# A change to a kernel

A Trainium2 kernel in raw Bass. Each change is traced through the code before it is run; then its result is given, and at the end why.

## The inputs

From the reference program:

~~~python
D_MODEL = 1024
BATCH = 1
SEQ = 256
DEPTH = 2
N_MEM = 256
HEAD_DIM = 64
MEM_HEADS = 4
MEM_WIDTH = MEM_HEADS * HEAD_DIM
MAIN_WIDTH = D_MODEL - MEM_WIDTH
GLA_HEADS = 4
GLA_DV = MAIN_WIDTH // GLA_HEADS
GLA_DK = GLA_DV // 2
GLA_LOWRANK = 16
GLA_TAU = 16.0
GLA_CHUNK = 64
SWA_HEADS = MAIN_WIDTH // HEAD_DIM
SWA_KV_HEADS = 4
WINDOW = 128
ROPE_DIM = HEAD_DIM // 4
ROPE_THETA = 500000.0
D_FF = 2816
N_EXPERTS = 8
TOP_K = 2
D_FF_EXPERT = 3584
EPS = 1e-6
N_LAYERS_A = (DEPTH + 1) // 2
N_LAYERS_B = DEPTH // 2
W_IN_A = 2 * GLA_HEADS * GLA_DK + MAIN_WIDTH + GLA_LOWRANK + MAIN_WIDTH + MEM_WIDTH
W_IN_B = SWA_HEADS * HEAD_DIM + 2 * SWA_KV_HEADS * HEAD_DIM + MEM_WIDTH
kernel_name = "hybrid_gla_swa_sink_memxattn_moe"
_drawn_inputs = setup_inputs
def setup_inputs(seed: int = 0) -> dict:
    key = jax.random.key(seed)
    ks = jax.random.split(key, 20)
    f32 = jnp.float32
    def w(k, shape, fan_in):
        return jax.random.normal(k, shape, f32) * (fan_in ** -0.5)
    def gain(k, shape):
        return 1.0 + 0.05 * jax.random.normal(k, shape, f32)
    x = jax.random.normal(ks[0], (BATCH, SEQ, D_MODEL), f32)
    mem = jax.random.normal(ks[1], (BATCH, N_MEM, D_MODEL), f32)
    offsets = jax.random.randint(ks[2], (BATCH, 1), 0, 4096, dtype=jnp.int32)
    positions = offsets + jnp.arange(SEQ, dtype=jnp.int32)[None, :]
    return {
        "x": x,
        "mem": mem,
        "positions": positions,
        "mix_norm": gain(ks[3], (DEPTH, D_MODEL)),
        "w_in_a": w(ks[4], (N_LAYERS_A, D_MODEL, W_IN_A), D_MODEL),
        "gla_gate_w": w(ks[5], (N_LAYERS_A, GLA_LOWRANK, GLA_HEADS * GLA_DK), GLA_LOWRANK),
        "gla_gate_b": 2.0 + 0.1 * jax.random.normal(ks[6], (N_LAYERS_A, GLA_HEADS * GLA_DK), f32),
        "gla_out_norm": gain(ks[7], (N_LAYERS_A, GLA_DV)),
        "w_in_b": w(ks[8], (N_LAYERS_B, D_MODEL, W_IN_B), D_MODEL),
        "swa_sinks": 0.5 * jax.random.normal(ks[9], (N_LAYERS_B, SWA_HEADS), f32),
        "mem_norm": gain(ks[10], (DEPTH, D_MODEL)),
        "w_mem_kv": w(ks[11], (DEPTH, D_MODEL, 2 * MEM_WIDTH), D_MODEL),
        "w_out": w(ks[12], (DEPTH, D_MODEL, D_MODEL), D_MODEL),
        "ffn_norm": gain(ks[13], (DEPTH, D_MODEL)),
        "ffn_w_gate_up": w(ks[14], (N_LAYERS_A, D_MODEL, 2 * D_FF), D_MODEL),
        "ffn_w_down": w(ks[15], (N_LAYERS_A, D_FF, D_MODEL), D_FF),
        "router_w": w(ks[16], (N_LAYERS_B, D_MODEL, N_EXPERTS), D_MODEL),
        "exp_w_gate_up": w(ks[17], (N_LAYERS_B, N_EXPERTS, D_MODEL, 2 * D_FF_EXPERT), D_MODEL),
        "exp_w_down": w(ks[18], (N_LAYERS_B, N_EXPERTS, D_FF_EXPERT, D_MODEL), D_FF_EXPERT),
        "final_norm": gain(ks[19], (D_MODEL,)),
    }
def setup_inputs(seed=0):
    import zlib
    import numpy as np
    out = dict(_drawn_inputs(seed))
    spreads = {}
    factors = {'swa_sinks': 4.684, 'mem_norm': 4.273}
    for name, (base, spread) in spreads.items():
        noise = np.random.default_rng([zlib.crc32(name.encode()), seed]).standard_normal(out[name].shape)
        drawn = base * np.exp(spread * noise) if base else spread * noise
        out[name] = __import__('jax').numpy.asarray(drawn.astype(out[name].dtype))
    for name, factor in factors.items():
        out[name] = (out[name] * factor).astype(out[name].dtype)
    return out
~~~

## The kernel

This version passes the check below. Parts that the changes do not touch are left out, as marked.

~~~python
import math
from contextlib import ExitStack
import numpy as np
import concourse.bass as bass
import concourse.mybir as mybir
F32 = mybir.dt.float32
F32R = mybir.dt.float32r
I32 = mybir.dt.int32
U32 = mybir.dt.uint32
ALU = mybir.AluOpType
ACT = mybir.ActivationFunctionType
AX = mybir.AxisListType
P = 128
D = 1024
KT = D // P
TOK = 256
TB = TOK // P
HD = 64
MEM_W = 256
MAIN_W = D - MEM_W
GH, GDV, GDK, LOWRANK = 4, 192, 96, 16
GQK = GH * GDK
GLA_TAU, GLA_CHUNK = 16.0, 64
WINDOW = 128
SH, SKV = 12, 4
# ... lines 26 to 36 left out
RAW, SPLIT = 3, 6
UNIT = 2048
A_V, A_GLR, A_R, A_QM = 2 * GQK, 2 * GQK + MAIN_W, 2 * GQK + MAIN_W + LOWRANK, 2 * GQK + 2 * MAIN_W + LOWRANK
B_QK = (SH + SKV) * HD
U_A0, U_KV0, U_A1, U_A2, U_KV1, U_A3, U_A4, U_AQM = 0, 2, 4, 6, 8, 10, 12, 14
# ... lines 42 to 48 stand in the diff
Q_PAIRS = [(0, 3), (1, 4), (2, 5), (6, 9), (7, 10), (8, 11)]
Q_ORDER = [h for pair in Q_PAIRS for h in pair]
GROUP = 4
GLA_KV = [(1, 2), (3, 4), (0, 5)]
GLA_O = [(1, 2), (3, 4)]
# ... lines 54 to 56 left out
def build(nc, x_in, mem_in, positions, mix_norm, w_in_a, gla_gate_w, gla_gate_b, gla_out_norm, w_in_b,
          swa_sinks, mem_norm, w_mem_kv, w_out, ffn_norm, ffn_w_gate_up, ffn_w_down, router_w,
          exp_w_gate_up, exp_w_down, final_norm, out):
    ctx = ExitStack()
    with ctx:
# ... lines 62 to 75 left out
        hT = [sb("hT_hi", [P, KT, TOK], F32R), sb("hT_lo", [P, KT, TOK], F32R)]
        mT_at = place[0]
        mT = [sb("mT_hi", [P, KT, TOK], F32R), sb("mT_lo", [P, KT, TOK], F32R)]
        kmT = [sb(f"mem_kT{l}", [P, 2, TOK]) for l in range(2)]
        vm = [sb(f"mem_v{l}", [P, TB, MEM_W]) for l in range(2)]
        qmT_at = place[0]
        qmT = sb("mem_qT", [P, 2, TOK])
# ... lines 83 to 87 left out
        before = sb("before_matrix", [P, P])
# ... lines 89 to 96 left out
        router_raw = sb("router_raw", [P, KT, NE])
# ... lines 98 to 103 left out
        small = sb("small", [P, 64])
# ... lines 105 to 108 left out
        xT = sb_at("xT", [P, KT, TOK], F32, hT_at)
# ... lines 110 to 116 left out
        attn = sb_at("gla_attn", [P, TB, GH, P], F32, E1)
        la = sb_at("gla_log_alpha", [P, TB, GQK], F32, mT_at + 8192 + 3072)
        abs_g = sb_at("gla_abs_gate", [P, TB, GQK], F32, E1)
        ln_g = sb_at("gla_ln_gate", [P, TB, GQK], F32, E1 + 3072)
        state = [sb_at(f"gla_state{i}", [GDK, GH, GDV], F32, mT_at + a) for i, a in enumerate((0, 3072, 8192))]
        mp = sb_at("mem_probs", [P, TB, 2, 2, TOK], F32, mT_at)
        mpT = sb_at("mem_probsT", [P, 2, 2, TB, TOK], F32, hT_at + 8192)
        o_squares = sb_at("gla_squares", [P, GH, GDV], F32, hT_at + 8192)
        qdT = sb_at("gla_qT", [GDK, TB, GH, P], F32, hT_at)
        kdT = sb_at("gla_kT", [GDK, TB, GH, P], F32, hT_at + 4096)
# ... lines 127 to 130 left out
        qk = sb_at("swa_qk", [P, TB, SH + SKV, HD], F32, E0)
        v_sb = vm[0]
        S = sb_at("swa_scores", [P, SH, 3 * P], F32, E0 + 8192)
        rope = [sb_at(f"rope{i}", [P, TB, SH + SKV, ROPE_HALF], F32, E0 + 8192 + i * 1024) for i in range(4)]
        qkT = sb_at("swa_qkT", [P, KT, TOK], F32, hT_at)
# ... lines 136 to 142 left out
        e_aT = [hT[h][:, 0:4, P:TOK] for h in range(2)]
# ... lines 144 to 147 left out
        o_sb = z[:, :, 0:MAIN_W].rearrange("p t (h v) -> p t h v", h=GH)
        bank = [ctx.enter_context(nc.psum_tensor(f"bank{i}", [P, 512], F32)) for i in range(8)]
# ... lines 150 to 154 left out
        weights_hi, weights_lo, weights_used = sem("weights_hi"), sem("weights_lo"), sem("weights_used")
# ... lines 156 to 164 left out
        proj_act, proj_dve = sem("proj_act"), sem("proj_dve")
        mscore, mmax, mprob, mnorm = sem("mem_scores"), sem("mem_max"), sem("mem_probs"), sem("mem_norm")
# ... lines 167 to 170 left out
        cum_done, gexp = sem("cum_done"), sem("gla_exps")
        decay_done, decay_ready = sem("decay_done"), sem("decay_ready")
# ... lines 173 to 201 left out
        def tiles(ap, k0, nk, c0, w):
            return ap[k0 * P:(k0 + nk) * P, c0:c0 + w].rearrange("(k p) c -> p k c", p=P)
        wa, wb, wo = w_in_a[0], w_in_b[0], [w_out[0], w_out[1]]
        wgu, wdn = ffn_w_gate_up[0], ffn_w_down[0]
        halves = lambda ap, c0, w: [tiles(ap, 0, 4, c0, w), tiles(ap, 4, 4, c0, w)]
        units = halves(wa, 1536, 512) + halves(w_mem_kv[0], 0, 512)
        units += halves(wa, 0, 512) + halves(wa, 512, 512) + halves(w_mem_kv[1], 0, 512)
        units += halves(wa, 1024, 512) + halves(wa, 2048, A_QM - 2048)
        units += [tiles(wa, 0, 8, A_QM, MEM_W)]
        units += [tiles(wo[0], 2 * p, 2, 0, D) for p in OUT_PAIRS]
# ... lines 212 to 218 stand in the diff
            return buf[:, 0:nk * w].rearrange("p (k c) -> p k c", k=nk)
        def halves_of(words):
            return [slice(0, words // 2), slice(words // 2, words)]
        def size(n):
            return 4 * (A_QM - 2048) if U_A4 <= n < U_AQM else UNIT
        def qk_pieces(t, half, b):
            src = b[:].rearrange("p (h d) -> p h d", d=HD)
# ... lines 226 to 231 left out
        def _(sp):
            for i, g in enumerate((mix_norm, mem_norm, ffn_norm)):
# ... lines 234 to 255 left out
            load(U_B0 - 1, U_B0 - 1, wdn[F_DENSE - F_STEP:F_DENSE, :].rearrange("(k p) c -> p k c", p=P))
            for i, src in enumerate(tail):
                load(U_B0 + i, U_B0 + i, src)
# ... lines 259 to 287 left out
            def then(ins):
                count[0] += 1
                ins.then_inc(pool_chain, 1)
                pool.wait_ge(pool_chain, count[0])
# ... lines 292 to 331 left out
        def _(pe):
            mm = nc.tensor.matmul
            tr = nc.tensor.transpose
            def passes(psum, st, mv, first, last):
                mm(psum, st[0], mv[0], start=first, stop=False)
                mm(psum, st[1], mv[0], start=False, stop=False)
                return mm(psum, st[0], mv[1], start=False, stop=last)
# ... lines 339 to 351 left out
            def project(n, k0, nk, w, st, banks, first, last, c0=0, cw=None):
                u = unit(n, nk, w)
                cw = w if cw is None else cw
                for k in range(nk):
                    for t in range(TB):
                        s = [a[:, k0 + k, t * P:(t + 1) * P] for a in st]
                        ins = passes(bank[banks[t]][:, 0:cw], s, [a[:, k, c0:c0 + cw] for a in u],
                                     first and k == 0, last and k == nk - 1)
                return ins
            def chunk(n, w, banks, turns=None):
                for i in range(2):
                    if turns is not None:
                        pe.wait_ge(turned_lo, turns + 2 * i + 2)
                    project(n + i, 4 * i, 4, w, hT, banks, i == 0, i == 1).then_inc(weights_used, 1)
            def mem_kv(n, banks):
                for h in range(2):
                    u = unit(n + h, 4, 512)
                    for k in range(4):
# ... lines 370 to 374 left out
                        for t in range(TB):
                            ins = passes(bank[banks[2 + t]][:, 0:MEM_W], [a[:, t * P:(t + 1) * P] for a in mem_k],
                                         [a[:, k, MEM_W:2 * MEM_W] for a in u], first, last)
                    ins.then_inc(weights_used, 1)
            def mem_query(n, banks):
                u = unit(n, KT, MEM_W)
                for i in range(2):
                    for k in range(KT):
                        ins = passes(bank[banks[i]][:, 0:TOK], [a[:, k, i * P:(i + 1) * P] for a in u],
                                     [a[:, k, :] for a in hT], k == 0, k == KT - 1)
                ins.then_inc(weights_used, 1)
            def mem_scores():
                for t in range(TB):
                    for par in range(2):
                        for i in range(2):
                            r = slice(par * HD, (par + 1) * HD)
                            ins = mm(bank[1 + 2 * t + par][:, i * TOK:(i + 1) * TOK],
                                     qmT[r, i, t * P:(t + 1) * P], kmT[layer[0]][r, i, :], start=True, stop=True)
                    ins.then_inc(mscore, 1)
            def mem_turn():
                for t in range(TB):
                    pe.wait_ge(mnorm, 2 * layer[0] + t + 1)
                    for par in range(2):
                        b = bank[1 + 2 * t + par]
                        for i in range(2):
                            for mb in range(TB):
                                c = (2 * i + mb) * P
                                ins = tr(b[:, c:c + P], mp[:, t, par, i, mb * P:(mb + 1) * P], ident[:])
                        ins.then_inc(mturn, 1)
            def mem_outputs(b):
                pe.wait_ge(mturned_a, 2 * layer[0] + 2)
                pe.wait_ge(mturned_d, 2 * layer[0] + 2)
                for par in range(2):
                    for i in range(2):
                        for mb in range(TB):
                            h = 2 * i + par
                            ins = mm(bank[b][par * HD:(par + 1) * HD, i * TOK:(i + 1) * TOK],
                                     vm[layer[0]][:, mb, h * HD:(h + 1) * HD], mpT[:, par, i, mb, :],
                                     start=(mb == 0), stop=(mb == TB - 1))
                ins.then_inc(mout, 1)
            def seed(banks):
                for t in range(TB):
                    for h in range(2):
                        mm(bank[banks[2 * t + h]][:], ident[:], x[:, t, h * 512:(h + 1) * 512], start=True, stop=False)
# ... lines 419 to 426 left out
            def start_out(n):
                seed(OUT_BANKS)
                pe.wait_ge(mout_lo, layer[0] + 1)
                rows_product(unit(n, 2, D), 6, mT, OUT_BANKS, False).then_inc(weights_used, 1)
            def finish_out(n):
                for pair in range(3):
                    pe.wait_ge(mainT_lo, 3 * layer[0] + pair + 1)
                    ins = rows_product(unit(n + 1 + pair, 2, D), 2 * pair, mT, OUT_BANKS, pair == 2)
                    ins.then_inc(weights_used, 1)
# ... lines 436 to 443 left out
            project(U_A0, 0, 4, 512, hT, (0, 1), True, False).then_inc(weights_used, 1)
# ... lines 445 to 447 left out
            project(U_A0 + 1, 4, 4, 512, hT, (0, 1), False, True).then_inc(weights_used, 1)
# ... lines 449 to 453 left out
            pe.wait_ge(proj_act, 1)
            pe.wait_ge(proj_dve, 1)
# ... lines 456 to 461 left out
            pe.wait_ge(proj_act, 2)
            pe.wait_ge(proj_dve, 2)
            pe.wait_ge(params_loaded, 16 * 6)
            for t in range(TB):
                ins = mm(bank[2 + t][:, 0:GQK], glrT[:, t * P:(t + 1) * P], gate_w[:], start=True, stop=True)
# ... lines 467 to 469 left out
            pe.wait_ge(proj_act, 3)
            pe.wait_ge(proj_dve, 3)
# ... lines 472 to 475 left out
            for t in range(TB):
                pe.wait_ge(la_ready, t + 1)
                for i, m in enumerate((cum_m, rem_m)):
                    ins = mm(bank[4 + 2 * t + i][:, 0:GQK], m[:], la[:, t, :], start=True, stop=True)
                ins.then_inc(cum_done, 1)
            chunk(U_A4, A_QM - 2048, (2, 3))
            pe.wait_ge(proj_act, 4)
            pe.wait_ge(proj_dve, 4)
# ... lines 484 to 505 stand in the diff
                    ins.then_inc(gturn, 1)
            mem_turn()
            for t in range(TB):
                pe.wait_ge(gturned_q, t + 1)
                pe.wait_ge(gturned_k, t + 1)
                for h in range(GH):
                    ins = mm(bank[5 + t][:, h * P:(h + 1) * P], kdT[:, t, h, :], qdT[:, t, h, :], start=True, stop=True)
                ins.then_inc(gattn, 1)
            mem_outputs(7)
            for c in range(3):
# ... lines 516 to 518 left out
                for h in range(GH):
                    ins = mm(bank[GLA_KV[c][h // 2]][0:GDK, (h % 2) * GDV:(h % 2 + 1) * GDV],
                             ex[2][r, t, h * GDK:(h + 1) * GDK], z[r, t, A_V + h * GDV:A_V + (h + 1) * GDV],
                             start=True, stop=True)
                ins.then_inc(gkv, 1)
            for t in range(TB):
                pe.wait_ge(gattn_ready, t + 1)
                pe.wait_ge(gstate, 2 * t + 1)
                for h in range(GH):
                    o = bank[GLA_O[t][h // 2]][:, (h % 2) * GDV:(h % 2 + 1) * GDV]
                    ins = mm(o, attn[:, t, h, :], z[:, t, A_V + h * GDV:A_V + (h + 1) * GDV],
                             start=True, stop=False, skip_group_check=True)
                    for c in (1,) if t == 0 else (2, 3):
                        r = slice(c % 2 * GLA_CHUNK, (c % 2 + 1) * GLA_CHUNK)
                        ins = mm(o[r, :], qdT[:, t, h, r], state[c - 1][:, h, :], start=False, stop=True,
# ... lines 534 to 551 left out
            def gate_up(n, par, m, turns=None):
                for i in range(2):
                    u = unit(n + i, KT, F_STEP, m)
                    for f in range(2):
                        for k in range(KT):
                            if turns is not None and i == 0 and f == 0 and k % 2 == 0:
                                pe.wait_ge(turned_lo, turns + k // 2 + 1)
                            ins = passes(bank[4 + 2 * par + i][:, f * TOK:(f + 1) * TOK],
                                         [a[:, k, f * P:(f + 1) * P] for a in u], [a[:, k, :] for a in hT],
                                         k == 0, k == KT - 1)
                    ins.then_inc(weights_used, 1)
            def ffn_down(n, par, m, last=False):
                rows_product(unit(n, 2, D, m), 0, f_aT[par], FFN_BANKS, last).then_inc(weights_used, 1)
# ... lines 565 to 571 left out
                    ffn_down(U_FFN + 4 + 3 * s, (j0 - 1) % 2, i)
            pe.wait_ge(f_lo, F_STEPS)
            ffn_down(U_B0 - 1, 0, 0, True)
            to_T(x, 4)
            chunk(U_B0, 512, (0, 1), 16)
# ... lines 577 to 591 stand in the diff
                        src = qk[:, t, 2 * j:2 * j + 2, :].rearrange("p h d -> p (h d)")
                        ins = tr(bank[(5, 6, 7, 0)[b]][:, i * TOK + t * P:i * TOK + (t + 1) * P], src, ident[:])
                ins.then_inc(sturn, 1)
            mem_turn()
            pe.wait_ge(sturned_a, 2)
            pe.wait_ge(sturned_d, 2)
            for j in range(6):
# ... lines 599 to 602 left out
                for par in range(2):
                    r = slice(par * HD, (par + 1) * HD)
                    q, k = qkT[r, j, :], qkT[r, 6 + j // 3, :]
                    b = bank[(5, 6, 7, 0)[2 * (j % 2) + par]]
                    mm(b[:, 0:P], q[:, 0:P], k[:, 0:P], start=True, stop=True)
                    ins = mm(b[:, P:3 * P], q[:, P:TOK], k[:, 0:TOK], start=True, stop=True)
                    ins.then_inc(sscore, 1)
            pe.wait_ge(sscaled, SH)
            start_out(U_OUT1)
            for n in range(SH + 1):
# ... lines 613 to 620 left out
                if n > 0:
# ... lines 622 to 625 left out
                    kv = slice(h // 3 * HD, (h // 3 + 1) * HD)
                    o = bank[SWA_O[h // 4]][(h % 2) * HD:(h % 2 + 1) * HD, :]
                    c = h // 2 % 2 * TOK
                    mm(o[:, c:c + P], v_sb[:, 0, kv], spT[m % 4][:, 0:P], start=True, stop=True)
                    mm(o[:, c + P:c + TOK], v_sb[:, 0, kv], spT[m % 4][:, P:2 * P], start=True, stop=False)
                    ins = mm(o[:, c + P:c + TOK], v_sb[:, 1, kv], spT[m % 4][:, 2 * P:3 * P], start=False, stop=True)
                    ins.then_inc(sout, 1)
            finish_out(U_OUT1)
            to_T(x, 6, 1)
            for i, b in enumerate((1, 2, 3, 0)):
# ... lines 636 to 639 left out
                for k in (2 * b, 2 * b + 1):
                    for t in range(TB):
                        ins = mm(bank[t][:, 0:NE], xT[:, k, t * P:(t + 1) * P], router_raw[:, k, :],
# ... lines 643 to 646 left out
            mm(bank[2][:, 0:NE], before[:], mask[0], start=True, stop=True)
            mm(bank[3][:, 0:NE], ones[:], mask[0], start=True, stop=False)
            mm(bank[3][:, 0:NE], before[:], mask[1], start=False, stop=True)
            mm(bank[4][:, 0:NE], ones[:], mask[0], start=True, stop=False)
            mm(bank[4][:, 0:NE], ones[:], mask[1], start=False, stop=True).then_inc(ranks, 1)
            def expert_gate_up(i, n, m, gathers=None):
                for h in range(2):
# ... lines 654 to 656 left out
                    for k in range(4):
                        ins = passes(bank[i][:], [a[:, 4 * h + k, 0:P] for a in hT], [a[:, k, :] for a in u],
                                     h == 0 and k == 0, h == 1 and k == 3)
                    ins.then_inc(weights_used, 1)
# ... lines 661 to 664 left out
            def expert_down(n, m, first, last):
                for i in range(2):
# ... lines 667 to 672 left out
                    ins.then_inc(weights_used, 1)
            def gather(count):
# ... lines 675 to 677 left out
                for k in range(KT):
                    for b in range(TB):
                        ins = mm(bank[6 + k // 4][:, k % 4 * P:(k % 4 + 1) * P], xn[:, b, k * P:(k + 1) * P],
# ... lines 681 to 700 left out
            with pe.Fori(0, total) as t:
# ... lines 702 to 720 left out
                for h in range(2):
                    pe.wait_ge(e_y_lo, t * 2 + (h + 1))
                    for b in range(TB):
# ... lines 724 to 726 left out
                        ins = mm(o[:], pickT[:, b * P:(b + 1) * P], y_s[1][:, h * 512:(h + 1) * 512],
# ... lines 728 to 730 left out
        def _(act):
            A = nc.scalar.activation
            fed = [0]
            def split(n, m=0, words=UNIT):
                act.wait_ge(weights_landed[n % RAW], m * 32 + 16 * (n // RAW + 1))
                if not isinstance(m, int) or n >= SPLIT:
                    act.wait_ge(weights_used, m * 6 + (n - SPLIT + 1))
# ... lines 738 to 744 left out
            def then(ins):
                chain[0] += 1
                ins.then_inc(act_chain, 1)
                act.wait_ge(act_chain, chain[0])
# ... lines 749 to 760 left out
            def scaled_out(dst, b, last_unit, count, col):
                act.wait_ge(weights_used, last_unit + 1)
                act.wait_ge(scales_ready, count)
                A(dst, b, ACT.Copy, scale=stats[:, col:col + 1]).then_inc(proj_act, 1)
            def kv_out(l, last_unit):
                act.wait_ge(weights_used, last_unit + 1)
# ... lines 767 to 777 left out
            def chunk_out(dst, b, last_unit):
                act.wait_ge(weights_used, last_unit + 1)
                A(dst, b, ACT.Copy).then_inc(proj_act, 1)
            def qk_out(half, b, last_unit):
                act.wait_ge(weights_used, last_unit + 1)
# ... lines 783 to 785 left out
                ins.then_inc(proj_act, 1)
            def mem_probs(l, col, t):
                act.wait_ge(mmax, 2 * l + t + 1)
                for par in range(2):
                    for i in range(2):
                        c = 4 * t + 2 * par + i
                        ins = A(mp[:, t, par, i, :], bank[1 + 2 * t + par][:, i * TOK:(i + 1) * TOK], ACT.Exp,
                                bias=small[:, 8 + c:9 + c], scale=stats[:, col + t:col + t + 1],
                                accum_out=small[:, 16 + c:17 + c])
                        ins.then_inc(mprob, 1)
# ... lines 796 to 808 left out
            def y_out(banks, last_unit):
                act.wait_ge(weights_used, last_unit + 1)
# ... lines 811 to 815 left out
            turned_hi_of(hT[0], 0, 0, (0, 1))
            feed(1)
            turned_hi_of(hT[0], 0, 0, (2, 3))
# ... lines 819 to 825 left out
            scaled_out(z[:, 0, 1536:2048], bank[0][:], U_A0 + 1, 1, 2)
# ... lines 827 to 829 left out
            scaled_out(z[:, 0, 0:512], bank[2][:], U_A1 + 1, 1, 2)
            turned_hi_of(mT[0], 2, 24)
            feed(2)
            scaled_out(z[:, 0, 512:1024], bank[0][:], U_A2 + 1, 1, 2)
# ... lines 834 to 839 left out
            for t in range(TB):
                A(abs_g[:, t, :], abs_g[:, t, :], ACT.Exp, scale=-1.0).then_inc(act_chain, 1)
# ... lines 842 to 847 left out
            scaled_out(z[:, 0, 1024:1536], bank[0][:], U_A3 + 1, 1, 2)
            feed(2)
            for t in range(TB):
                act.wait_ge(cum_done, t + 1)
                cum, rem = bank[4 + 2 * t][:, 0:GQK], bank[5 + 2 * t][:, 0:GQK]
                A(ex[0][:, t, :], cum, ACT.Exp).then_inc(gexp, 1)
                A(ex[1][:, t, :], cum, ACT.Exp, scale=-1.0).then_inc(gexp, 1)
                A(ex[2][:, t, :], rem, ACT.Exp).then_inc(gexp, 1)
            scaled_out(z[:, 0, 2048:A_QM], bank[2][:, 0:A_QM - 2048], U_A4 + 1, 1, 2)
# ... lines 857 to 870 stand in the diff
            mem_turned(0)
            act.wait_ge(proj_act, 5)
            act.wait_ge(proj_dve, 5)
            for t in range(TB):
                A(z[:, t, A_R:A_QM], z[:, t, A_R:A_QM], ACT.Silu).then_inc(silu_r, 1)
            mem_out_hi(0, 7)
            for t in range(TB):
                act.wait_ge(go, t + 1)
                for b in range(2):
                    for h in range(2):
                        c = 40 + 4 * t + 2 * b + h
                        A(o_squares[:, 2 * b + h, :], bank[GLA_O[t][b]][:, h * GDV:(h + 1) * GDV], ACT.Square,
                          accum_out=small[:, c:c + 1]).then_inc(act_chain, 1)
                chain[0] += GH
                act.wait_ge(act_chain, chain[0])
                A(small[:, 40 + 4 * t:44 + 4 * t], small[:, 40 + 4 * t:44 + 4 * t], ACT.Sqrt, bias=EPS,
# ... lines 887 to 897 left out
            turned_hi_of(hT[0], 3, 32)
            def ffn_silu(par, last_unit, m, done):
                act.wait_ge(weights_used, m * 6 + (last_unit + 1))
# ... lines 901 to 920 left out
            assert fed[0] == U_B0 - 1 + SPLIT
            y_out(FFN_BANKS, U_B0 - 1)
            turned_hi_of(hT[0], 4, 8)
# ... lines 924 to 928 left out
            A(rope_c[:, 1], rope_c[:, 0], ACT.Sin).then_inc(sincos, 1)
            A(rope_c[:, 2], rope_c[:, 2], ACT.Sin).then_inc(sincos, 1)
            feed(2)
            qk_out(0, bank[0], U_B0 + 1)
# ... lines 933 to 947 stand in the diff
                act.wait_ge(smax, g + 1)
                for t in range(TB):
                    for n in range(GROUP * g, GROUP * (g + 1)):
                        sc = S[:, n, 0:P] if t == 0 else S[:, n, P:3 * P]
                        c = 2 * GROUP * g + GROUP * t + n % GROUP
                        A(sc, sc, ACT.Exp, bias=swa[:, 1, c:c + 1], accum_out=swa[:, 2, c:c + 1]).then_inc(sprob, 1)
                act.wait_ge(sgap, g + 1)
                cols = swa[:, 3, 2 * GROUP * g:2 * GROUP * (g + 1)]
                A(cols, cols, ACT.Exp).then_inc(ssink, 1)
# ... lines 957 to 972 left out
            y_out(OUT_BANKS, U_OUT1 + 3)
# ... lines 974 to 983 left out
            A(route[:, 32:34], route[:, 32:34], ACT.Exp).then_inc(gap_exp, 1)
            assert fed[0] == U_EXP + SPLIT
            def gathered_hi(count):
                for b in range(2):
                    act.wait_ge(gathered, count * 2 + (b - 1))
                    A(hT[0][:, 4 * b:4 * b + 4, 0:P], bank[6 + b][:].rearrange("p (k s) -> p k s", k=4),
# ... lines 990 to 993 left out
            def gate_silu(m, s):
                act.wait_ge(weights_used, m * 6 + (U_EXP + 6))
# ... lines 996 to 1003 left out
            with act.Fori(0, total) as t:
                steps = act.snap(t * E_STEPS)
                act.wait_ge(weights_used, steps * 6 + (U_EXP + 2))
# ... lines 1007 to 1033 left out
                act.wait_ge(weights_used, steps * 6 + (U_EXP + E_UNITS))
# ... lines 1035 to 1051 left out
        def _(dve):
            V = nc.vector
            MUL, ADD, SUB = ALU.mult, ALU.add, ALU.subtract
# ... lines 1055 to 1066 left out
            def then(ins):
                chain[0] += 1
                ins.then_inc(dve_chain, 1)
                dve.wait_ge(dve_chain, chain[0])
            def scales(col, mem_col, count):
                dve.wait_ge(root_ready, count)
                then(V.reciprocal(stats[:, col:col + 2], stats[:, col:col + 2]))
                V.tensor_scalar(stats[:, mem_col:mem_col + 2], stats[:, col:col + 2], HD ** -0.5, None,
                                MUL).then_inc(scales_ready, 1)
            def normalise(dst, src, col, count):
                dve.wait_ge(root_ready, count)
                then(V.reciprocal(stats[:, col:col + 2], stats[:, col:col + 2]))
                for t in range(TB):
                    ins = V.tensor_scalar(dst[:, t, :], src[:, t, :], stats[:, col + t:col + t + 1], None, MUL)
                ins.then_inc(normed, 1)
            def turned_lo_of(dst, call, gain_col, banks=range(4)):
                for b in banks:
                    dve.wait_ge(turned_hi, 4 * call + b + 1)
                    for i in range(2):
                        k = 2 * b + i
                        ins = V.scalar_tensor_tensor(
                            dst[1][:, k, :], bank[4 + b][:, i * TOK:(i + 1) * TOK],
                            gains[:, gain_col + k:gain_col + k + 1], dst[0][:, k, :].bitcast(F32), MUL, SUB)
                    ins.then_inc(turned_lo, 1)
            def chunk_out(dst, b, last_unit):
                dve.wait_ge(weights_used, last_unit + 1)
                V.tensor_copy(dst, b).then_inc(proj_dve, 1)
            def scaled_out(dst, b, last_unit, col):
                dve.wait_ge(weights_used, last_unit + 1)
                V.tensor_scalar(dst, b, stats[:, col + 1:col + 2], None, MUL).then_inc(proj_dve, 1)
            def kv_out(l, last_unit):
                dve.wait_ge(weights_used, last_unit + 1)
                for t in range(TB):
                    ins = V.tensor_copy(vm[l][:, t, :], bank[6 + t][:, 0:MEM_W])
                ins.then_inc(kv_dve, 1)
            def qk_out(half, b, last_unit):
                dve.wait_ge(weights_used, last_unit + 1)
                for dst, src in qk_pieces(1, half, b):
                    ins = V.tensor_scalar(dst, src, stats[:, 7:8], None, MUL)
                ins.then_inc(proj_dve, 1)
            def mem_max(l, col, t):
                dve.wait_ge(mscore, 2 * l + t + 1)
                for par in range(2):
                    c = 4 * t + 2 * par
                    V.tensor_reduce(small[:, c:c + 2], bank[1 + 2 * t + par][:].rearrange("p (i s) -> p i s", i=2),
                                    AX.X, ALU.max).then_inc(dve_chain, 1)
                chain[0] += 2
# ... lines 1114 to 1126 stand in the diff
                    src = bank[2 + 2 * t][:].rearrange("p (i m s) -> p i m s", i=2, m=2)
                    for i in range(2):
                        ins = V.tensor_copy(mpT[:, 1, i, :, t * P:(t + 1) * P], src[:, i])
                    ins.then_inc(mturned_d, 1)
            def mem_out_lo(l, b):
# ... lines 1132 to 1139 left out
            def y_out(banks, last_unit):
                dve.wait_ge(weights_used, last_unit + 1)
# ... lines 1142 to 1145 left out
            turned_lo_of(hT, 0, 0, (0, 1))
            feed(1)
            turned_lo_of(hT, 0, 0, (2, 3))
# ... lines 1149 to 1154 left out
            scaled_out(z[:, 1, 1536:2048], bank[1][:], U_A0 + 1, 2)
# ... lines 1156 to 1158 left out
            scaled_out(z[:, 1, 0:512], bank[3][:], U_A1 + 1, 2)
# ... lines 1160 to 1163 left out
            scaled_out(z[:, 1, 512:1024], bank[1][:], U_A2 + 1, 2)
            feed(2)
            kv_out(1, U_KV1 + 1)
            for t in range(TB):
                dve.wait_ge(ln_ready, t + 1)
                V.scalar_tensor_tensor(la[:, t, :], bank[2 + t][:, 0:GQK], 0.0, ln_g[:, t, :],
                                       ALU.min, SUB).then_inc(la_ready, 1)
            feed(2)
            scaled_out(z[:, 1, 1024:1536], bank[1][:], U_A3 + 1, 2)
            feed(2)
            dve.wait_ge(proj_act, 3)
            dve.wait_ge(proj_dve, 3)
            for t in range(TB):
                q, k = z[:, t, 0:GQK], z[:, t, GQK:2 * GQK]
                dve.wait_ge(gexp, 3 * t + 3)
                V.scalar_tensor_tensor(q, q, GDK ** -0.5, ex[0][:, t, :], MUL, MUL).then_inc(gdec, 1)
                V.tensor_tensor(ex[2][:, t, :], k, ex[2][:, t, :], MUL).then_inc(gdec, 1)
                V.tensor_tensor(k, k, ex[1][:, t, :], MUL).then_inc(gdec, 1)
            scaled_out(z[:, 1, 2048:A_QM], bank[3][:, 0:A_QM - 2048], U_A4 + 1, 2)
            feed(2)
            chunk_out(qmT[:, 1, :], bank[1][:, 0:TOK], U_AQM)
# ... lines 1185 to 1202 stand in the diff
                    for b in range(2):
                        ins = V.tensor_copy(state[0][:, 2 * b:2 * b + 2, :],
                                            bank[GLA_KV[0][b]][0:GDK, 0:2 * GDV].rearrange("p (h v) -> p h v", h=2))
                else:
                    dve.wait_ge(gstate, c)
                    for h in range(GH):
                        d = 32 + 4 * (c - 1) + h
                        ins = V.scalar_tensor_tensor(
                            state[c][:, h, :], state[c - 1][:, h, :], small[0:GDK, d:d + 1],
                            bank[GLA_KV[c][h // 2]][0:GDK, (h % 2) * GDV:(h % 2 + 1) * GDV], MUL, ADD)
                ins.then_inc(gstate, 1)
            for t in range(TB):
                dve.wait_ge(silu_r, t + 1)
                r = z[:, t, A_R:A_QM].rearrange("p (h v) -> p h v", h=GH)
                ins = V.tensor_tensor(r, r, gla_gain[:].unsqueeze(1).broadcast_to([P, GH, GDV]), MUL)
                then(ins)
            for t in range(TB):
                dve.wait_ge(oroot, t + 1)
                c = 40 + 4 * t
                then(V.reciprocal(small[:, c:c + 4], small[:, c:c + 4]))
                for h in range(GH):
                    o = bank[GLA_O[t][h // 2]][:, h % 2 * GDV:(h % 2 + 1) * GDV]
                    ins = V.scalar_tensor_tensor(o_sb[:, t, h, :], o, small[:, c + h:c + h + 1],
                                                 z[:, t, A_R + h * GDV:A_R + (h + 1) * GDV], MUL, MUL)
# ... lines 1227 to 1233 left out
            turned_lo_of(hT, 3, 32)
            feed(1)
            def ffn_act(par, up_unit, m, done):
                dve.wait_ge(weights_used, m * 6 + (up_unit + 1))
                dve.wait_ge(f_silu_ready, done)
                V.tensor_tensor(f_act[par][:], f_silu[par][:], bank[5 + 2 * par][:], MUL).then_inc(f_act_ready, 1)
# ... lines 1240 to 1253 left out
            y_out(FFN_BANKS, U_B0 - 1)
            turned_lo_of(hT, 4, 8)
# ... lines 1256 to 1268 left out
            for i in range(ROPE_HALF):
                ins = V.tensor_scalar(ang.rearrange("p (t i) -> p t i", t=TB)[:, :, i:i + 1],
                                      stats[:, 20:22].unsqueeze(2), float(np.float32(freq[i])), None, MUL)
            then(ins)
            magic = 1.5 * 2 ** 23
            then(V.tensor_scalar(turn, ang, 1 / (2 * math.pi), magic, MUL, ADD))
# ... lines 1275 to 1277 left out
            for c in (c1, c2, 2 * math.pi - c1 - c2):
                then(V.scalar_tensor_tensor(ang, turn, -c, ang, MUL, ADD))
            edge = float(np.nextafter(np.float32(math.pi), np.float32(0)))
            then(V.tensor_scalar(ang, ang, edge, -edge, ALU.min, ALU.max))
            then(V.scalar_tensor_tensor(rope_c[:, 2], ang, -1.0, ang, MUL, ALU.max))
            V.tensor_scalar(rope_c[:, 2], rope_c[:, 2], -1.0, math.pi / 2, MUL, ADD).then_inc(angles, 1)
            feed(2)
            qk_out(0, bank[1], U_B0 + 1)
            feed(2)
            qk_out(1, bank[3], U_B1 + 1)
            dve.wait_ge(sincos, 2)
            dve.wait_ge(proj_act, 8)
            dve.wait_ge(proj_dve, 8)
            for t in range(TB):
                def per_head(a):
                    return a[:, t * 8:t * 8 + 8].unsqueeze(1).broadcast_to([P, SH + SKV, ROPE_HALF])
                sin, cos = per_head(rope_c[:, 1]), per_head(rope_c[:, 2])
                x1, x2 = qk[:, t, :, 0:ROPE_HALF], qk[:, t, :, ROPE_HALF:2 * ROPE_HALF]
                for i, (a, b) in enumerate(((x1, cos), (x2, sin), (x2, cos), (x1, sin))):
                    ins = V.tensor_tensor(rope[i][:, t], a, b, MUL)
                then(ins)
# ... lines 1299 to 1319 stand in the diff
                V.tensor_reduce(m[:, 0:GROUP], S[:, heads, 0:P], AX.X, ALU.max)
                then(V.tensor_reduce(m[:, GROUP:2 * GROUP], S[:, heads, P:3 * P], AX.X, ALU.max))
                then(V.tensor_tensor(m, m, sinks_at[:, cols], ALU.max))
                V.tensor_scalar(swa[:, 1, cols], m, -1.0, None, MUL).then_inc(smax, 1)
                V.tensor_tensor(swa[:, 3, cols], sinks_at[:, cols], m, SUB).then_inc(sgap, 1)
            def group_norm(g):
                dve.wait_ge(sprob, 2 * GROUP * (g + 1))
                dve.wait_ge(ssink, g + 1)
                den = swa[:, 2, 2 * GROUP * g:2 * GROUP * (g + 1)]
                then(V.tensor_tensor(den, den, swa[:, 3, 2 * GROUP * g:2 * GROUP * (g + 1)], ADD))
                then(V.reciprocal(den, den))
                for t in range(TB):
                    sc = S[:, GROUP * g:GROUP * (g + 1), 0:P] if t == 0 else S[:, GROUP * g:GROUP * (g + 1), P:3 * P]
# ... lines 1333 to 1340 stand in the diff
            group_norm(1)
            group_norm(2)
            for n in range(1, SH, 2):
                dve.wait_ge(spturn, n + 1)
# ... lines 1345 to 1353 left out
            y_out(OUT_BANKS, U_OUT1 + 3)
            for b in (1, 2, 3):
                dve.wait_ge(turned, 20 + b + 1)
                for k in (2 * b, 2 * b + 1):
                    ins = V.tensor_scalar(xT[:, k, :], bank[4 + b][:, (k % 2) * TOK:(k % 2 + 1) * TOK],
                                          gains[:, 40 + k:41 + k], None, MUL)
# ... lines 1360 to 1362 left out
            then(V.reciprocal(stats[:, 8:10], stats[:, 8:10]))
            def expert_tokens(t):
                V.scalar_tensor_tensor(xn[:, t, :], x[:, t, :], stats[:, 8 + t:9 + t], ffn_gain[:], MUL,
                                       MUL).then_inc(normed, 1)
            expert_tokens(0)
            dve.wait_ge(logits, 1)
            for t in range(TB):
                ins = V.tensor_scalar(route[:, NE * t:NE * (t + 1)], bank[t][:, 0:NE],
                                      stats[:, 8 + t:9 + t], None, MUL)
# ... lines 1372 to 1381 left out
            for t in range(TB):
                ins = V.tensor_tensor(one_hot[:, t], iota[:, 0:NE].unsqueeze(1).broadcast_to([P, 2, NE]),
                                      route[:, 40 + 2 * t:42 + 2 * t].unsqueeze(2).broadcast_to([P, 2, NE]),
# ... lines 1385 to 1388 left out
            V.tensor_tensor(route[:, 32:34].unsqueeze(2), top[:, :, 1:2], top[:, :, 0:1], SUB).then_inc(gap_ready, 1)
            expert_tokens(1)
            def slots(r):
                for t in range(TB):
                    c = 96 + 16 * t + NE * r
                    ins = V.scalar_tensor_tensor(route[:, c:c + 8], bank[2 + t][:, 0:NE], 1.0 - P * r,
                                                 route[:, 64 + NE * t:72 + NE * t], ADD, MUL)
# ... lines 1396 to 1413 left out
            then(V.reciprocal(route[:, 34:36], route[:, 34:36]))
            then(V.tensor_tensor(route[:, 36:38], route[:, 34:36], route[:, 32:34], MUL))
            for t in range(TB):
                c = 160 + 16 * t
                ins = V.tensor_scalar(route[:, c:c + 8], route[:, c:c + 8], route[:, 34 + t:35 + t], None, MUL)
            then(ins)
            for t in range(TB):
                c = 160 + 16 * t
                for r in range(ROUNDS):
                    g = 128 + 16 * t + NE * r
                    ins = V.scalar_tensor_tensor(route[:, g:g + 8], route[:, c + 8:c + 16], route[:, 36 + t:37 + t],
                                                 route[:, c:c + 8], MUL, ADD)
            then(ins)
            def gathered_lo(count):
                for b in range(2):
                    dve.wait_ge(gath_hi, count * 2 + (b - 1))
                    V.tensor_tensor(hT[1][:, 4 * b:4 * b + 4, 0:P], bank[6 + b][:].rearrange("p (k s) -> p k s", k=4),
                                    hT[0][:, 4 * b:4 * b + 4, 0:P].bitcast(F32), SUB).then_inc(gath_lo, 1)
            def activate(s, up_unit, m):
                dve.wait_ge(weights_used, m * 6 + (up_unit + 1))
                dve.wait_ge(e_silu_ready, s)
                V.tensor_tensor(e_act[:], e_silu[:], bank[1][:], MUL).then_inc(e_act_ready, 1)
# ... lines 1436 to 1453 left out
            with dve.Fori(0, total) as t:
# ... lines 1455 to 1489 left out
                with dve.If(total > t + 1):
# ... lines 1491 to 1493 left out
                    for h in range(2):
                        dve.wait_ge(scattered, t * 4 + (2 * h + 6))
                        V.tensor_scalar(y_scaled[2 * h + 1][:], bank[(7, 2)[h]][:], gate_now[:, 1:2],
                                        None, MUL).then_inc(y_weighted_dve, 1)
# ... lines 1498 to 1507 left out
            for b in range(TB):
                dve.wait_ge(root_ready, 5 + b)
                then(V.reciprocal(stats[:, 10 + b:11 + b], stats[:, 10 + b:11 + b]))
                V.scalar_tensor_tensor(out_sb[:, b, :], x[:, b, :], stats[:, 10 + b:11 + b], final_gain[:],
                                       MUL, MUL).then_inc(normed, 1)
# ... lines 1513 to 1530 left out
~~~

## The check

Each version is built for the chip and then run in the instruction-level simulator with its race detector on. The run must end, and the outputs must be finite and agree with the reference within bounds. A version can fail by a data race, a semaphore race, a deadlock, NaN or inf, wrong values, a read of memory that it has not written, or a refusal by the build. The simulator fills memory that was never written with NaN and refuses most reads of bytes that still belong to an earlier tile.

## Change 1, to the kernel above

~~~diff
--- before.py
+++ after.py
@@ -42,7 +42,7 @@
 U_OUT0 = 15
 U_FFN = 19
 U_B0 = U_FFN + 3 * F_STEPS
-U_B1, U_BV, U_BQM, U_OUT1 = U_B0 + 2, U_B0 + 4, U_B0 + 5, U_B0 + 6
+U_B1, U_BQM, U_BV, U_OUT1 = U_B0 + 2, U_B0 + 4, U_B0 + 5, U_B0 + 6
 U_EXP = U_OUT1 + 4
 E_UNITS = 6 * E_STEPS
 OUT_PAIRS = [3, 0, 1, 2]
@@ -212,7 +212,7 @@
         assert len(units) == U_FFN
         ffn_gu = [tiles(wgu, 0, 8, 0, F_STEP), tiles(wgu, 0, 8, F_DENSE, F_STEP)]
         tail = halves(wb, 0, 512) + halves(wb, 512, 512)
-        tail += [tiles(wb, 0, 8, B_QK, SKV * HD), tiles(wb, 0, 8, B_QK + SKV * HD, MEM_W)]
+        tail += [tiles(wb, 0, 8, B_QK + SKV * HD, MEM_W), tiles(wb, 0, 8, B_QK, SKV * HD)]
         tail += [tiles(wo[1], 2 * p, 2, 0, D) for p in OUT_PAIRS]
         assert U_B0 + len(tail) == U_EXP
         def unit_view(buf, nk, w):
@@ -484,22 +484,21 @@
             mem_query(U_AQM, (0, 1))
             pe.wait_ge(proj_act, 5)
             pe.wait_ge(proj_dve, 5)
-            pe.wait_ge(proj_act, 5)
-            pe.wait_ge(proj_dve, 5)
+            pe.wait_ge(proj_act, 6)
+            pe.wait_ge(proj_dve, 6)
+            pe.wait_ge(gexp, 6)
+            mem_scores()
             for i, (t, r) in enumerate(((0, slice(GLA_CHUNK, P)), (1, slice(0, GLA_CHUNK)))):
                 for h in range(GH):
-                    ins = mm(bank[2 + i][0:GDK, h:h + 1], la[r, t, h * GDK:(h + 1) * GDK],
+                    ins = mm(bank[0][0:GDK, i * GH + h:i * GH + h + 1], la[r, t, h * GDK:(h + 1) * GDK],
                              cum_m[r, P - 1:P] if i == 0 else cum_m[r, GLA_CHUNK - 1:GLA_CHUNK],
                              start=True, stop=True)
             ins.then_inc(decay_done, 1)
-            pe.wait_ge(proj_act, 6)
-            pe.wait_ge(proj_dve, 6)
-            pe.wait_ge(gexp, 6)
-            pe.wait_ge(decay_ready, 2)
-            mem_scores()
             for t in range(TB):
                 pe.wait_ge(gdec, 3 * t + 3)
                 for i in range(2):
+                    if t == 1 and i == 1:
+                        pe.wait_ge(decay_ready, 1)
                     for h in range(GH):
                         ins = tr(bank[(5, 6, 7, 0)[2 * t + i]][0:GDK, h * P:(h + 1) * P],
                                  z[:, t, i * GQK + h * GDK:i * GQK + (h + 1) * GDK], ident[:])
@@ -577,15 +576,16 @@
             chunk(U_B1, 512, (2, 3))
             pe.wait_ge(proj_act, 7)
             pe.wait_ge(proj_dve, 7)
-            project(U_BV, 0, KT, SKV * HD, hT, (0, 1), True, True).then_inc(weights_used, 1)
-            pe.wait_ge(proj_act, 8)
-            pe.wait_ge(proj_dve, 8)
-            mem_query(U_BQM, (2, 3))
-            pe.wait_ge(proj_act, 10)
-            pe.wait_ge(proj_dve, 10)
+            mem_query(U_BQM, (0, 1))
+            pe.wait_ge(proj_act, 9)
+            pe.wait_ge(proj_dve, 9)
             mem_scores()
+            project(U_BV, 0, KT, SKV * HD, hT, (7, 0), True, True).then_inc(weights_used, 1)
             pe.wait_ge(roped, 1)
             for b in range(4):
+                if b == 2:
+                    pe.wait_ge(proj_act, 10)
+                    pe.wait_ge(proj_dve, 10)
                 for i in range(2):
                     j = 2 * b + i
                     for t in range(TB):
@@ -857,14 +857,13 @@
             feed(2)
             chunk_out(qmT[:, 0, :], bank[0][:, 0:TOK], U_AQM)
             feed(1)
-            act.wait_ge(decay_done, 1)
-            for i in range(2):
-                A(small[0:GDK, 32 + 4 * i:36 + 4 * i], bank[2 + i][0:GDK, 0:GH], ACT.Exp).then_inc(decay_ready, 1)
             def qT_out(t):
                 act.wait_ge(gturn, 2 * t + 1)
                 A(qdT[:, t].rearrange("p h s -> p (h s)"), bank[(5, 7)[t]][0:GDK, :], ACT.Copy).then_inc(gturned_q, 1)
             nc.scalar.preload_act_table(ACT.Exp)
             mem_probs(0, 12, 0)
+            act.wait_ge(decay_done, 1)
+            A(small[0:GDK, 32:32 + 2 * GH], bank[0][0:GDK, 0:2 * GH], ACT.Exp).then_inc(decay_ready, 1)
             qT_out(0)
             mem_probs(0, 12, 1)
             qT_out(1)
@@ -933,15 +932,15 @@
             feed(2)
             qk_out(1, bank[2], U_B1 + 1)
             feed(U_EXP - fed[0])
-            scaled_out(v_sb[:, 0, :], bank[0][:, 0:MEM_W], U_BV, 2, 6)
-            chunk_out(qmT[:, 0, :], bank[2][:, 0:TOK], U_BQM)
+            chunk_out(qmT[:, 0, :], bank[0][:, 0:TOK], U_BQM)
             nc.scalar.preload_act_table(ACT.Exp)
             mem_probs(1, 14, 0)
+            mem_probs(1, 14, 1)
+            scaled_out(v_sb[:, 0, :], bank[7][:, 0:SKV * HD], U_BV, 2, 6)
             for b in (0, 2):
                 act.wait_ge(sturn, b + 1)
                 A(qkT[:, 2 * b:2 * b + 2, :].rearrange("p a b -> p (a b)"), bank[(5, 6, 7, 0)[b]][:],
                   ACT.Copy).then_inc(sturned_a, 1)
-            mem_probs(1, 14, 1)
             mem_turned(1)
             mem_out_hi(1, 1)
             for g in range(SH // GROUP):
@@ -1114,13 +1113,12 @@
                 dve.wait_ge(dve_chain, chain[0])
                 V.tensor_scalar(small[:, 8 + 4 * t:12 + 4 * t], small[:, 4 * t:4 * t + 4],
                                 stats[:, col + t:col + t + 1], -1.0, MUL, MUL).then_inc(mmax, 1)
-            def mem_norm(l):
-                for t in range(TB):
-                    dve.wait_ge(mprob, 8 * l + 4 * t + 4)
-                    den = small[:, 16 + 4 * t:20 + 4 * t]
-                    then(V.reciprocal(den, den))
-                    probs = mp[:, t].rearrange("p r i s -> p (r i) s")
-                    V.tensor_tensor(probs, probs, den.unsqueeze(2).broadcast_to([P, 4, TOK]), MUL).then_inc(mnorm, 1)
+            def mem_norm(l, t):
+                dve.wait_ge(mprob, 8 * l + 4 * t + 4)
+                den = small[:, 16 + 4 * t:20 + 4 * t]
+                then(V.reciprocal(den, den))
+                probs = mp[:, t].rearrange("p r i s -> p (r i) s")
+                V.tensor_tensor(probs, probs, den.unsqueeze(2).broadcast_to([P, 4, TOK]), MUL).then_inc(mnorm, 1)
             def mem_turned(l):
                 for t in range(TB):
                     dve.wait_ge(mturn, 4 * l + 2 * t + 2)
@@ -1185,18 +1183,19 @@
             feed(1)
             for t in range(TB):
                 mem_max(0, 12, t)
+            mem_norm(0, 0)
             for t in range(TB):
                 dve.wait_ge(gturn, 2 * t + 2)
                 V.tensor_copy(kdT[:, t].rearrange("p h s -> p (h s)"),
                               bank[(6, 0)[t]][0:GDK, :]).then_inc(gturned_k, 1)
-            mem_norm(0)
+            mem_norm(0, 1)
             mem_turned(0)
             for t in range(TB):
                 dve.wait_ge(gattn, t + 1)
                 V.tensor_tensor(attn[:, t], bank[5 + t][:].rearrange("p (h s) -> p h s", h=GH),
                                 causal[:].unsqueeze(1).broadcast_to([P, GH, P]), MUL).then_inc(gattn_ready, 1)
             mem_out_lo(0, 7)
-            dve.wait_ge(decay_ready, 2)
+            dve.wait_ge(decay_ready, 1)
             for c in range(3):
                 dve.wait_ge(gkv, c + 1)
                 if c == 0:
@@ -1299,21 +1298,23 @@
                 V.tensor_tensor(x1, rope[0][:, t], rope[1][:, t], SUB)
                 ins = V.tensor_tensor(x2, rope[2][:, t], rope[3][:, t], ADD)
             ins.then_inc(roped, 1)
-            scaled_out(v_sb[:, 1, :], bank[1][:, 0:MEM_W], U_BV, 6)
-            chunk_out(qmT[:, 1, :], bank[3][:, 0:TOK], U_BQM)
+            chunk_out(qmT[:, 1, :], bank[1][:, 0:TOK], U_BQM)
             for t in range(TB):
                 mem_max(1, 14, t)
+            for t in range(TB):
+                mem_norm(1, t)
+            scaled_out(v_sb[:, 1, :], bank[0][:, 0:SKV * HD], U_BV, 6)
             for b in (1, 3):
                 dve.wait_ge(sturn, b + 1)
                 V.tensor_copy(qkT[:, 2 * b:2 * b + 2, :].rearrange("p a b -> p (a b)"),
                               bank[(5, 6, 7, 0)[b]][:]).then_inc(sturned_d, 1)
-            mem_norm(1)
             mem_turned(1)
-            def group_max(g):
+            def group_scaled(g):
                 for n in range(GROUP * g, GROUP * (g + 1)):
                     dve.wait_ge(sscore, n + 1)
                     V.scalar_tensor_tensor(S[:, n, :], bank[(5, 6, 7, 0)[n % 4]][:, 0:3 * P], HD ** -0.5,
                                            window[:], MUL, ADD).then_inc(sscaled, 1)
+            def group_max(g):
                 dve.wait_ge(sscaled, GROUP * (g + 1))
                 heads, cols = slice(GROUP * g, GROUP * (g + 1)), slice(2 * GROUP * g, 2 * GROUP * (g + 1))
                 m = swa[:, 0, cols]
@@ -1333,8 +1334,11 @@
                     d = den[:, GROUP * t:GROUP * (t + 1)].unsqueeze(2).broadcast_to([P, GROUP, P * (t + 1)])
                     ins = V.tensor_tensor(sc, sc, d, MUL)
                 ins.then_inc(snorm, 1)
+            group_scaled(0)
             group_max(0)
             mem_out_lo(1, 1)
+            group_scaled(1)
+            group_scaled(2)
             group_max(1)
             group_max(2)
             group_norm(0)
~~~

### Trace

**Step 1. The hunks in order.**
1. Constants: U_BQM becomes U_B0+4 and U_BV becomes U_B0+5.
2. `tail`: the query tile now precedes the V tile.
3. PE, layer A: `mem_scores()` (banks 1–4) moves ahead of the decay products. These go to bank 0, columns 0–7. The wait on decay_ready becomes 1 and sits before the (t=1, i=1) transposes.
4. PE, layer B: query to banks 0,1; waits of 9; scores; V to banks 7,0; waits of 10 before b=2.
5. ACT, layer A: one Exp of `small[:, 32:40]` from bank 0, after the first mem_probs.
6. ACT, layer B: query copy, both mem_probs, V from bank 7, then qkT copies.
7. DVE: `mem_norm(l, t)` for one t.
8. DVE, layer A: `mem_norm(0, 0)` before the kdT copies, `mem_norm(0, 1)` after; decay_ready 1.
9. DVE, layer B: query copy, maxima, norms, V from bank 0, then qkT copies; group_scaled split from group_max.
10. DVE: new order of the group calls.

**Step 2. Unit swap.** Does each consumer get its own weights? `load(U_B0 + i, U_B0 + i, src)` follows `tail`: index 4 is the query tile, index 5 the V tile. PE takes `mem_query(U_BQM...)` and then `project(U_BV...)`, so units are still consumed in number order and weights_used counts stay monotone. Both tiles are 8 × 256 = 2048 words, which is UNIT. ACT feeds to U_EXP = U_B0+10. Its last split, n = U_B0+9, waits for weights_used n-6+1 = U_B0+4, met once U_B1+1 is used. This feed on ACT therefore does not wait for the two swapped units. DVE has no feed between its copies in either version.

**Step 3. Layer A, scores into banks 1–4.** Who read them last? Bank 1 held the query half that DVE copies, its sixth proj_dve increment (A0, A1, A2, A3, A4, QM). Banks 2 and 3 held A4, increment 5. Bank 4 held `cum`, read by Exps counted in gexp. The lines `pe.wait_ge(proj_act, 6)`, `pe.wait_ge(proj_dve, 6)` and `pe.wait_ge(gexp, 6)` all precede `mem_scores()`. They also cover both halves of qmT.

**Step 4. Layer A, decay in bank 0.** The earlier content is the query half read by ACT, covered by proj_act 6. Columns are i*4+h, 0 to 7, partitions 0–95, each a single start/stop product. On the PSUM page, start clears bits but no data, so earlier columns survive a later start. ACT reads exactly `bank[0][0:GDK, 0:2 * GH]` after decay_done 1. The result goes to small 32–39, which is what DVE indexes as 32+4(c-1)+h. `la` lies at mT_at+11264 to 14336, while mp covers 0 to 8192, so nothing has replaced it.

Who next writes bank 0? The transposes take banks 5, 6, 7, 0; the last is t=1, i=1, behind `pe.wait_ge(decay_ready, 1)`. One increment exists now, and both printed waits ask for 1. DVE waits for it before c=1 reads small.

**Step 5. Layer A for a cycle.** PE: scores, decay, transposes to 5 and 6, bank 7, then decay_ready. ACT: mem_probs 0 needs mmax 1; decay; qT_out(0) needs gturn 1; mem_probs 1 needs mmax 2; qT_out(1) needs gturn 3. DVE: both maxima first, then `mem_norm(0, 0)` waits for mprob 4, which ACT gives before its decay wait. kdT t=1 waits for gturn 4, needing decay_ready, already reachable. `mem_norm(0, 1)` waits for mprob 8, given after qT_out(0). No loop closes.

**Step 6. Early norm beside ACT.** mem_norm(0,0) touches small 16–19 and mp t=0; ACT's mem_probs t=1 writes small 20–23 and mp t=1. They are disjoint. Could mem_turn t=0 overwrite banks 1,2 while they are still being read? It waits for mnorm 1, which follows mprob 4 and DVE's own max. Banks 3,4 are separate. DVE's max of t=1 reads 3,4 while ACT reads 1,2. gattn writes banks 5 and 6 after gturned_q/k for each t; `mem_outputs(7)` follows gturned_q 2, after ACT's read of bank 7.

**Step 7. Layer B counts.** Both engines: qk half 0 gives 7, half 1 gives 8, query gives 9, V gives 10. Query writes banks 0,1 after 7/7. Scores write 1–4 after 9/9, covering banks 2,3 (8), bank 1 (DVE's copy at 9), and qmT. Bank 4 was last used for `to_T(x, 4)`; `chunk(U_B0, 512, (0, 1), 16)` waited for turned_lo 20, the fifth call's last. The same wait frees banks 5–7.

V goes to `(7, 0)`: t=0 in bank 7, t=1 in bank 0. Bank 0's query half was read by ACT at 9. ACT reads bank 7 into `v_sb[:, 0]` and DVE reads bank 0 into `v_sb[:, 1]`: matching halves, matching scale columns 6 and 7, after U_BV+1. Transposes b=0,1 use banks 5,6; b=2,3 use 7,0 behind the waits of 10. Those waits also precede the use of v_sb in the output products.

**Step 8. Layer B scale column.** mem_probs(1,14,0) on ACT now precedes the scaled_out that waits for scales_ready 2. Is stats[14] ordered? `act.wait_ge(mmax, 2 * l + t + 1)` waits for a DVE instruction that itself reads stats col 14 and follows its writer in the Vector queue, which the PSUM page calls strict FIFO. On DVE many chained waits of the rope code, such as `then(ins)`, stand between that writer and this instruction. Closed by mmax. ACT's qk_out body is left out.

**Step 9. Layer B aliases and cycle.** qkT covers hT_hi and mpT covers hT_lo, and the V product still reads hT. qkT is written after sturn, and mpT after mturn, both on PE instructions later than V; the TensorE page has matmuls complete in program order. mp lies in the mT region, untouched by V. Waits: DVE's norms need mprob 12 and 16, from ACT, which needs mmax 3 and 4, given before the norms. V copies then need PE's V product, which waits for 9/9. PE at b=2 needs 10/10. There is no cycle.

**Step 10. Groups.** `group_scaled(0)`, max(0), mem_out_lo, scaled(1), scaled(2), max(1), max(2). Scaled needs sscore up to 12 from PE. PE's waits inside the j loop are left out; its bank rotation of four calls for sscaled, which scaled(1) and (2) supply in order. max(g) still waits `sscaled, GROUP * (g + 1)` and reads only its heads. ACT gets smax 2 later than before, but nothing printed makes sscore depend on it. group_norm(0) still follows, with sprob 8 and ssink 1.

**Step 11. Weighing.** No fault was found. The riskiest new access is the bank 0 decay value, read by ACT while transposes approach that bank; `pe.wait_ge(decay_ready, 1)` closes it. Next is V in banks 7 and 0, closed by the waits of 10 at b=2. The remaining doubt lies in left-out lines (the waits in the j loop, Pool). The forecast is a pass.

Verdict before the run: it passes the check (chance of passing: 90 in 100).

### Result

The version failed with a data race.

~~~text
PsumBankConflict: PSUM bank conflict (core 0): PE WRITE(bank0) and the earlier PE WRITE(bank0) both use PSUM bank 0, partitions 0-31, and nothing orders them: the earlier instruction is PE instruction #549 and engine PE is only synchronized with PE instructions through #537. PSUM collision: two Tensor Engine matmuls from different row tiles (stationary operands at SBUF partitions 64 and 0, tiling mode 64x128) write the same PSUM bank quadrant (partitions 0-95 and 0-95) without ordering. The PE array runs different row tiles of one tiling mode concurrently; on trn2 this is NRT error 1004 (PSUM_COLLISION) at 4 or more fp32 columns per matmul and silently wrong sums at 1-2 columns.
Prior Instruction I-1207 :  PE Matmult out=[dt.float32@bank0_set+3:[[512, 96], [1, 1]]] in=[dt.float32@cum_matrix_76_set+8319:[[128, 64], [1, 1]], dt.float32@gla_log_alpha_108_set+49440:[[768, 64], [1, 96]]] start_tensor_calc=True stop_tensor_calc=True tile_size=(64, 128) tile_position=(64, 0) 
Current Instruction I-1208 :  PE Matmult out=[dt.float32@bank0_set+4:[[512, 96], [1, 1]]] in=[dt.float32@cum_matrix_76_set+63:[[128, 64], [1, 1]], dt.float32@gla_log_alpha_108_set+384:[[768, 64], [1, 96]]] start_tensor_calc=True stop_tensor_calc=True tile_size=(64, 128) tile_position=(0, 0) 
~~~

## Trying a fix

Both named instructions are decay products on bank 0, partitions 0-95. The prior one, at `bank0_set+3`, is i=0, h=3; it reads `la[64:128, 0]` in row tile 64. The current one, at `+4`, is i=1, h=0; it reads `la[0:64, 1]` in row tile 0. PE is synchronized only through #537, the prior product is #549, and no wait stands between the two groups. The line `bank[0][0:GDK, i * GH + h:i * GH + h + 1]` set this off: the groups formerly used banks 2 and 3. Disjoint columns do not help. A repair can complete i=0 before i=1 starts, or split the banks. An own-semaphore wait keeps bank 0 and the single Exp. ACT must then wait for 2. The other printed products on 64-row tiles keep one row tile per bank or lie outside the change.

~~~diff
--- before.py
+++ after.py
@@ -494,5 +494,7 @@
                              cum_m[r, P - 1:P] if i == 0 else cum_m[r, GLA_CHUNK - 1:GLA_CHUNK],
                              start=True, stop=True)
-            ins.then_inc(decay_done, 1)
+                ins.then_inc(decay_done, 1)
+                if i == 0:
+                    pe.wait_ge(decay_done, 1)
             for t in range(TB):
                 pe.wait_ge(gdec, 3 * t + 3)
@@ -863,5 +865,5 @@
             nc.scalar.preload_act_table(ACT.Exp)
             mem_probs(0, 12, 0)
-            act.wait_ge(decay_done, 1)
+            act.wait_ge(decay_done, 2)
             A(small[0:GDK, 32:32 + 2 * GH], bank[0][0:GDK, 0:2 * GH], ACT.Exp).then_inc(decay_ready, 1)
             qT_out(0)
~~~

The increment sits on the fourth i=0 product, and matmuls complete in program order, so the wait for 1 closes the whole first group before row tile 0 enters bank 0. The second increment follows that wait, and ACT's wait for 2 covers all eight columns. PE waits only for its own earlier work, so no cycle arises. The risk left is a fault in layer B that this early stop hid, likely around left-out waits. Chance of passing: 86 in 100.

The patched version passed the check.

The pass confirms that no reported hazard is left once the i=0 group completes before i=1 starts; the patched version was not run on a chip. The patch cures the fault: the wait counts a completed product, and matmuls complete in program order. It gives up the overlap of the two groups and holds back PE's later work until the first is done. Shared bank 0 and the single Exp remain.

## Why change 1 failed

The deciding rule is in the message and in the Trainium skill's PSUM page: issue order does not separate different row tiles of one tiling mode in one bank and quadrant. The original kernel was protected by `bank[2 + i]`.

A chip would be harmed (not run): each matmul has one fp32 column, the range where both sources report silently wrong sums.

The trace in hindsight. Step 4 went wrong. It noted "Columns are i*4+h, 0 to 7, partitions 0–95, each a single start/stop product" and, between the products themselves, tested only whether a later start destroys earlier columns. It assumed that TensorE writes to one bank are ordered among themselves. The printed slices and the removed `bank[2 + i]` were enough to see the fault.

Step 8 leaned on the strict FIFO of the Vector queue for a value written and read there. The VectorE page says that order does not make a same-engine read-after-write safe; the intervening `then` waits are the better support.

Step 2's "DVE has no feed between its copies" is too broad: `feed(2)` stands between its two `qk_out` calls, though none stands between the query and V copies.

Step 11 ranked the bank 0 access as riskiest but named only the ACT read against the transposes, a hazard that the wait on decay_ready does close. The patched version adds the missing wait between the two groups of products.

To carry over. When a change merges small matmul outputs into one PSUM bank, compare the start partitions of their SBUF operands: products from different row tiles of one tiling mode that share a bank and quadrant need separate banks, a real wait or an explicit drain, even when their columns are disjoint.
